# A change to a kernel

A Trainium2 kernel in Tile. Each change is traced through the code before it is run; then its result is given, and at the end why.

## The inputs

From the reference program:

~~~python
D_MODEL = 1024
BATCH = 1
SEQ = 256
DEPTH = 2
NORM_EPS = 1e-6
D_FF = 2816
CONV_CH = 1024
CONV_WIDTH = 31
SSM_D_INNER = 1024
SSM_HEAD_DIM = 64
SSM_HEADS = SSM_D_INNER // SSM_HEAD_DIM
SSM_GROUPS = 2
SSM_STATE = 128
SSM_CONV_WIDTH = 4
SSM_CHUNK = 128
SSM_XBC = SSM_D_INNER + 2 * SSM_GROUPS * SSM_STATE
HYB_IN_COLS = 2 * CONV_CH + SSM_D_INNER + SSM_XBC + SSM_HEADS
HYB_MIX_WIDTH = CONV_CH + SSM_D_INNER
ATTN_HEAD_DIM = 64
ATTN_HEADS = 8
DILATED_PATTERNS = ((128, 1), (512, 4), (2048, 16))
ATTN_GROUPS = len(DILATED_PATTERNS)
ATTN_BLOCK = 128
ATTN_QKV_COLS = 3 * ATTN_GROUPS * ATTN_HEADS * ATTN_HEAD_DIM
ATTN_OUT_WIDTH = ATTN_HEADS * ATTN_HEAD_DIM
N_EVEN = (DEPTH + 1) // 2
N_ODD = DEPTH // 2
kernel_name = 'hybrid_conv_ssd_dilated_attn_macaron'
_drawn_inputs = setup_inputs
def setup_inputs(seed: int = 0) -> dict:
    key = jax.random.key(seed)
    ks = jax.random.split(key, 20)
    def normal(k, shape, scale):
        return jax.random.normal(k, shape, jnp.float32) * scale
    x = normal(ks[0], (BATCH, SEQ, D_MODEL), 1.0)
    norm_g = 1.0 + normal(ks[1], (DEPTH, 6, D_MODEL), 0.05)
    ffn_w1 = normal(ks[2], (DEPTH, 2, D_MODEL, 2 * D_FF), D_MODEL ** -0.5)
    ffn_w2 = normal(ks[3], (DEPTH, 2, D_FF, D_MODEL), D_FF ** -0.5)
    hyb_w_in = normal(ks[4], (N_EVEN, D_MODEL, HYB_IN_COLS), D_MODEL ** -0.5)
    conv_dw_w = normal(ks[5], (N_EVEN, CONV_WIDTH, CONV_CH), CONV_WIDTH ** -0.5)
    conv_dw_b = normal(ks[6], (N_EVEN, CONV_CH), 0.02)
    conv_ln_g = 1.0 + normal(ks[7], (N_EVEN, CONV_CH), 0.05)
    conv_ln_b = normal(ks[8], (N_EVEN, CONV_CH), 0.02)
    ssm_conv_w = normal(ks[9], (N_EVEN, SSM_CONV_WIDTH, SSM_XBC), SSM_CONV_WIDTH ** -0.5)
    ssm_conv_b = normal(ks[10], (N_EVEN, SSM_XBC), 0.02)
    dt0 = jnp.exp(jax.random.uniform(ks[11], (N_EVEN, SSM_HEADS), jnp.float32, math.log(1e-3), math.log(1e-1)))
    ssm_dt_bias = dt0 + jnp.log(-jnp.expm1(-dt0))
    ssm_a_log = jnp.log(jax.random.uniform(ks[12], (N_EVEN, SSM_HEADS), jnp.float32, 1.0, 16.0))
    ssm_d = 1.0 + normal(ks[13], (N_EVEN, SSM_HEADS), 0.1)
    ssm_norm_g = 1.0 + normal(ks[14], (N_EVEN, SSM_D_INNER), 0.05)
    hyb_w_out = normal(ks[15], (N_EVEN, HYB_MIX_WIDTH, D_MODEL), HYB_MIX_WIDTH ** -0.5)
    attn_w_qkv = normal(ks[16], (N_ODD, D_MODEL, ATTN_QKV_COLS), D_MODEL ** -0.5)
    attn_w_o = normal(ks[17], (N_ODD, ATTN_OUT_WIDTH, D_MODEL), ATTN_OUT_WIDTH ** -0.5)
    return {'x': x, 'norm_g': norm_g, 'ffn_w1': ffn_w1, 'ffn_w2': ffn_w2, 'hyb_w_in': hyb_w_in, 'conv_dw_w': conv_dw_w, 'conv_dw_b': conv_dw_b, 'conv_ln_g': conv_ln_g, 'conv_ln_b': conv_ln_b, 'ssm_conv_w': ssm_conv_w, 'ssm_conv_b': ssm_conv_b, 'ssm_dt_bias': ssm_dt_bias, 'ssm_a_log': ssm_a_log, 'ssm_d': ssm_d, 'ssm_norm_g': ssm_norm_g, 'hyb_w_out': hyb_w_out, 'attn_w_qkv': attn_w_qkv, 'attn_w_o': attn_w_o}
def setup_inputs(seed=0):
    import zlib
    import numpy as np
    out = dict(_drawn_inputs(seed))
    spreads = {}
    factors = {'conv_ln_b': 5.765, 'ssm_conv_b': 2.676}
    for name, (base, spread) in spreads.items():
        noise = np.random.default_rng([zlib.crc32(name.encode()), seed]).standard_normal(out[name].shape)
        drawn = base * np.exp(spread * noise) if base else spread * noise
        out[name] = jnp.asarray(drawn.astype(out[name].dtype))
    for name, factor in factors.items():
        out[name] = (out[name] * factor).astype(out[name].dtype)
    return out
~~~

## The kernel

This version passes the check below. Parts that the changes do not touch are left out, as marked.

~~~python
from contextlib import ExitStack, contextmanager
import numpy as np
import concourse.bass as bass
import concourse.tile as tile
from concourse import mybir
from concourse._compat import with_exitstack
F32 = mybir.dt.float32
F32R = mybir.dt.float32r
BF16 = mybir.dt.bfloat16
AF = mybir.ActivationFunctionType
ALU = mybir.AluOpType
AX = mybir.AxisListType
PSUM = bass.MemoryType.PSUM
P = 128
D = 1024
DFF = 2816
SEQ = 256
NT = SEQ // P
KB = D // P
EPS = 1e-6
NCHUNK = DFF // 256
NEG = -1e30
DILATIONS = ((128, 1), (512, 4), (2048, 16))
RAW_BUFS = 2
W_BUFS = 6
AHEAD = 4
HURRY = 2000
LATE = 800
PIECE = 1024
FFN_BUFS = {"h": 8, "pr": 2, "pt": 4, "sg": 3, "a": 4, "w": 2, "t": 2}
HYB_BUFS = {"s": 14, "cv": 5, "pt": 4, "sg": 2, "a": 4, "w": 2, "t": 1, "c": 1}
ATT_BUFS = {"v": 4, "qk": 5, "s": 6, "pT": 3, "num": 2, "a": 4, "w": 2, "t": 2}
def _unit_a(cols512):
    a = cols512.reshape(KB, P, 512).transpose(1, 0, 2)
    return [a[:, 0:4].reshape(P, 2048), a[:, 4:8].reshape(P, 2048)]
def _unit_b(cols256):
    return [cols256.reshape(KB, P, 256).transpose(1, 0, 2).reshape(P, 2048)]
def _unit_k(rows256):
    return [rows256.reshape(2, P, D).transpose(1, 0, 2).reshape(P, 2048)]
def _ffn_units(w1, w2):
    def g(c):
        return w1[:, c * 256 : (c + 1) * 256]
    def u(c):
        return w1[:, DFF + c * 256 : DFF + (c + 1) * 256]
    def o(c):
        return _unit_k(w2[c * 256 : (c + 1) * 256])
# ... lines 47 to 59 left out
    def val(j):
        return w_in[:, j * 256 : (j + 1) * 256]
    def gate(j):
        return w_in[:, D + j * 256 : D + (j + 1) * 256]
# ... lines 64 to 77 left out
    def sec(s, g):
        a = s * 1536 + g * 512
        return w_qkv[:, a : a + 512]
# ... lines 81 to 91 left out
def _weight_units(i):
    w1, w2 = i["ffn_w1"], i["ffn_w2"]
    out = _ffn_units(w1[0, 0], w2[0, 0])
    out += _hyb_units(i["hyb_w_in"][0], i["hyb_w_out"][0])
    out += _ffn_units(w1[0, 1], w2[0, 1])
    out += _ffn_units(w1[1, 0], w2[1, 0])
    out += _attn_units(i["attn_w_qkv"][0], i["attn_w_o"][0])
    out += _ffn_units(w1[1, 1], w2[1, 1])
    return out
def _chan(a):
    k, c = a.shape
    return a.reshape(k, c // P, P).transpose(2, 1, 0).reshape(P, -1)
# ... lines 104 to 106 left out
    after = (p[:, None] > p[None, :]) * 1.0
    upto = (p[:, None] <= p[None, :]) * 1.0
    tabs = []
# ... lines 110 to 116 left out
C_ID, C_AFTER, C_UPTO, C_TAB = 0, P, 2 * P, 3 * P
N_TAB = 3 * 3 * P
N_CONST = C_TAB + N_TAB
H_DW, H_DB, H_LG, H_LB, H_SW, H_SB = 0, 248, 256, 264, 272, 320
N_CHAN = 332
class Kernel:
    def __init__(self, ctx, tc, x, weights, w_dt, gains, chan, heads, dt_bias, consts, out):
# ... lines 124 to 128 left out
        self.use_unit = 0
        self.units = {}
        self.bg = []
        pool = lambda name, bufs, **kw: ctx.enter_context(tc.tile_pool(name=name, bufs=bufs, **kw))
        self.raw = pool("raw", RAW_BUFS)
        self.wts = pool("wts", W_BUFS)
        self.across = pool("across", 8)
        self.gpool = pool("gpool", 2)
        self.small = pool("small", 12)
        self.keep = pool("keep", 1)
        nc = self.nc
        self.h = [self.keep.tile([P, D], F32, name=f"h{t}", tag=f"h{t}") for t in range(NT)]
        for t in range(NT):
            nc.sync.dma_start(out=self.h[t], in_=x[t * P : (t + 1) * P, :])
        cst = self.keep.tile([P, C_TAB], F32, name="cst", tag="cst")
        nc.sync.dma_start(out=cst, in_=consts[:, 0:C_TAB])
        self.cst, self.consts = cst, consts
        self.ident = cst[:, C_ID : C_ID + P]
        self.mhalf = self.keep.tile([P, 1], F32, name="mhalf", tag="mhalf")
        nc.gpsimd.memset(self.mhalf, -0.5)
        self.chan = self.keep.tile([P, N_CHAN], F32, name="chan", tag="chan")
        self.heads = self.keep.tile([P, 2, 16], F32, name="heads", tag="heads")
        self.dt_bias = self.keep.tile([16, 1], F32, name="dtb", tag="dtb")
        self.in_small = (chan, heads, dt_bias, w_dt)
    def nm(self, s):
        self.n += 1
        return f"{s}_{self.n}"
    def slot(self, shape, dt=F32, tag="s"):
        return self.phase_sb.tile(shape, dt, name=self.nm(tag), tag=tag, bufs=self.bufs[tag])
    @contextmanager
    def phase(self, name, bufs):
        self.bufs = bufs
        with self.tc.tile_pool(name=self.nm(name), bufs=1, reuse_waits="tile") as sb:
            with self.tc.tile_pool(name=self.nm(name), bufs=1, space=PSUM, reuse_waits="tile") as ps:
                self.phase_sb, self.phase_ps = sb, ps
                yield
    def sm(self, cols, tag=""):
        return self.small.tile([P, cols], F32, name=self.nm("m"), tag=f"m{cols}{tag}", bufs=4 if tag else 12)
    def ps(self, shape, tag="w"):
        return self.phase_ps.tile(shape, F32, name=self.nm("p" + tag), tag=tag, bufs=self.bufs[tag])
    def across_tile(self, tag, dt=F32, shape=(P, 512)):
        return self.across.tile(list(shape), dt, name=self.nm(tag), tag=tag, bufs=8 if tag == "x" else 2)
    def acc_tile(self):
        return [self.ps([P, 512], "a") for _ in range(2)]
    def gain(self, i):
        g = self.gpool.tile([P, D], F32, name=self.nm("g"), tag="g")
        self.nc.sync.dma_start(out=g, in_=self.gains[i : i + 1, :].partition_broadcast(P).rearrange("p a d -> p (a d)"))
        return g
    def split(self, hi, lo, src):
        self.nc.scalar.activation(hi, src, AF.Copy)
        self.nc.vector.tensor_tensor(out=lo, in0=src, in1=hi.bitcast(F32), op=ALU.subtract)
    def prefetch(self, upto):
        while self.next_unit < min(upto, self.weights.shape[0]):
            i = self.next_unit
            raw = self.raw.tile([P, 2048], F32, name=self.nm("raw"), tag="raw")
            self.nc.sync.dma_start(out=raw, in_=self.weights[i])
            hi = self.wts.tile([P, 2048], F32R, name=self.nm("wh"), tag="wh")
            lo = self.wts.tile([P, 2048], F32R, name=self.nm("wl"), tag="wl")
            with self.tc.high_priority(offset=-LATE):
                for c in range(0, 2048, PIECE):
                    self.split(hi[:, c : c + PIECE], lo[:, c : c + PIECE], raw[:, c : c + PIECE])
            self.units[i] = (hi, lo)
            self.next_unit += 1
    def unit(self, inner):
        i = self.use_unit
        self.use_unit += 1
        self.prefetch(i + 1 + AHEAD)
        hi, lo = self.units.pop(i)
        r = lambda a: a.rearrange("p (k n) -> p k n", n=inner)
        return r(hi), r(lo)
    def mm3(self, out, a, b, start, stop):
        mm = self.nc.tensor.matmul
        mm(out, a[0], b[0], start=start, stop=False)
        mm(out, a[0], b[1], start=False, stop=False)
        mm(out, a[1], b[0], start=False, stop=stop)
    def transposed_tile(self):
        pair = lambda: [self.across_tile("x", F32R, [P, NT, 2, P]) for _ in range(KB // 2)]
        return pair(), pair()
    def xa(self, xT, t, kb):
        return tuple(part[kb // 2][:, t, kb % 2, :] for part in xT)
    def xb(self, xT, kb):
        return tuple(part[kb // 2][:, :, kb % 2, :] for part in xT)
    def tok_major(self, ps_half, xT, t, units):
        for kb in range(KB):
            hi, lo = units[kb // 4]
            k = kb % 4
            self.mm3(ps_half, self.xa(xT, t, kb), (hi[:, k, :], lo[:, k, :]), kb == 0, kb == KB - 1)
    def feat_major(self, ps, xT, unit, blk):
        o = ps.rearrange("p (t n) -> p t n", t=NT)
        hi, lo = unit
        for kb in range(KB):
            w = tuple(a[:, kb, blk * P : (blk + 1) * P] for a in (hi, lo))
            x = self.xb(xT, kb)
            mm = self.nc.tensor.matmul
            mm(o, w[0], x[0], start=kb == 0, stop=False)
            mm(o, w[0], x[1], start=False, stop=False)
            mm(o, w[1], x[0], start=False, stop=kb == KB - 1)
    def acc_pairs(self, acc, lhs, unit, kk, start, stop):
        hi, lo = unit
        for hf in range(2):
            c = slice(hf * 512, (hf + 1) * 512)
            self.mm3(acc[hf], lhs, (hi[:, kk, c], lo[:, kk, c]), start, stop)
    def to_transposed(self, src, hi_of, lo_of, n):
        nc = self.nc
        for q in range(n // 4):
            ps = self.ps([P, 4, P], "t")
            for k in range(4):
                nc.tensor.transpose(ps[:, k, :], src[q][:, k * P : (k + 1) * P], self.ident)
            for j in range(2):
                nc.scalar.activation(hi_of(2 * q + j), ps[:, 2 * j : 2 * j + 2, :], AF.Copy)
            for j in range(2):
                nc.vector.tensor_tensor(out=lo_of(2 * q + j), in0=ps[:, 2 * j : 2 * j + 2, :], in1=hi_of(2 * q + j).bitcast(F32), op=ALU.subtract)
    def rstd(self, sums, eps, tag=""):
        nc = self.nc
        v = self.sm(1, tag)
        nc.vector.tensor_scalar(v, sums[:, 0:1], sums[:, 1:2], eps, ALU.add, ALU.add)
        r = self.sm(1, tag)
        nc.gpsimd.tensor_tensor(out=r, in0=v, in1=self.mhalf, op=ALU.pow)
        return r
    def sumsq(self, acc, src, scale):
        junk = self.gpool.tile([P, 512], BF16, name=self.nm("j"), tag="junk")
        self.nc.scalar.activation(junk, src, AF.Square, scale=scale, accum_out=acc)
    def post_pre(self, t, y, half, gpost, gpre, xT, last=False):
        with self.tc.high_priority(offset=HURRY):
            self._post_pre(t, y, half, gpost, gpre, xT, last)
    def _post_pre(self, t, y, half, gpost, gpre, xT, last):
        nc = self.nc
        f = 2.0 if half else 1.0
        h = self.h[t]
        hs = [slice(hf * 512, (hf + 1) * 512) for hf in range(2)]
        yg = [self.across_tile(f"y{t}") for _ in range(2)]
        if y is not None:
            ss = self.sm(2, t)
            for hf in range(2):
                self.sumsq(ss[:, hf : hf + 1], y[hf], f / 32.0)
                if hf == 1:
                    r = self.rstd(ss, f * f * EPS, t)
                nc.vector.tensor_tensor(out=yg[hf], in0=y[hf], in1=gpost[:, hs[hf]], op=ALU.mult)
        s2 = self.sm(2, t) if gpre is not None else None
        for hf in range(2):
            if y is not None:
                nc.vector.scalar_tensor_tensor(out=h[:, hs[hf]], in0=yg[hf], scalar=r, in1=h[:, hs[hf]], op0=ALU.mult, op1=ALU.add)
            if last:
                nc.sync.dma_start(out=self.out[t * P : (t + 1) * P, hs[hf]], in_=h[:, hs[hf]])
# ... lines 273 to 280 left out
        self.to_transposed(yg, lambda j: xT[0][j][:, t], lambda j: xT[1][j][:, t], KB)
    def gated_tok(self, xT, func, consume):
        nc = self.nc
        units = [[self.unit(512), self.unit(512)] for _ in range(2)]
        prods = []
        for t in range(NT):
            row = []
            for c in range(2):
                ps = self.ps([P, 512])
                self.tok_major(ps, xT, t, units[c])
                row.append(self.gate_mul(ps, func))
            prods.append(row)
        for c in range(2):
            pt = self.ps([P, NT, 2, P], "t")
            for t in range(NT):
                for b in range(2):
                    nc.tensor.transpose(pt[:, t, b, :], prods[t][c][:, b * P : (b + 1) * P], self.ident)
            consume(c, pt.rearrange("p t b n -> p b t n"))
    def gate_mul(self, ps, func, out=None):
        if out is None:
            out = self.slot([P, 256], tag="pt")
        sg = self.slot([P, 256], tag="sg")
        self.nc.scalar.activation(sg, ps[:, 0:256], func)
        self.nc.vector.tensor_tensor(out=out, in0=sg, in1=ps[:, 256:512], op=ALU.mult)
        return out
    def gated_feat(self, xT, func, tag):
        first, second = self.unit(256), self.unit(256)
        out = self.slot([P, 2, SEQ], tag=tag)
        for b in range(2):
            ps = self.ps([P, 512])
            self.feat_major(ps[:, 0:256], xT, first, b)
            self.feat_major(ps[:, 256:512], xT, second, b)
            self.gate_mul(ps, func, out[:, b, :])
        return out
    def ffn(self, xT, done):
        nc = self.nc
        hid = {}
        def hid_tile(c):
            hid[c] = tuple(self.slot([P, NT, 2, P], F32R, "h") for _ in range(2))
            return tuple(a.rearrange("p t b n -> p b t n") for a in hid[c])
        def consume(c, src):
            hi, lo = hid_tile(c)
            nc.scalar.activation(hi, src, AF.Copy)
            nc.vector.tensor_tensor(out=lo, in0=src, in1=hi.bitcast(F32), op=ALU.subtract)
        self.gated_tok(xT, AF.Silu, consume)
        acc = [None, None]
        def down(c, t, unit):
            if acc[t] is None:
                acc[t] = self.acc_tile()
            for b in range(2):
                self.acc_pairs(acc[t], (hid[c][0][:, t, b, :], hid[c][1][:, t, b, :]), unit, b, c == 0 and b == 0, c == NCHUNK - 1 and b == 1)
        for c in range(2, NCHUNK):
            pr = self.gated_feat(xT, AF.Silu, "pr")
            hi, lo = hid_tile(c)
            self.split(hi, lo, pr.rearrange("p b (t n) -> p b t n", t=NT))
            ready = [0, 1] if c == 2 else [c - 1] if c <= NCHUNK - 3 else []
            for d in ready:
                unit = self.unit(D)
                for t in range(NT):
# ... lines 340 to 345 left out
    def hybrid(self, xT, done):
        nc = self.nc
        chan = self.chan
        src_chan, src_heads, src_dtb, src_wdt = self.in_small
        glu = []
        def consume(c, src):
            g = self.slot([P, 2, SEQ], tag="cv")
            nc.scalar.activation(g.rearrange("p b (t n) -> p b t n", t=NT), src, AF.Copy)
            glu.append(g)
        self.gated_tok(xT, AF.Sigmoid, consume)
        for c in (2, 3):
            glu.append(self.gated_feat(xT, AF.Sigmoid, "cv"))
        def long_conv():
            out = []
            for j in range(4):
                acc = self.ps([P, 2, SEQ], "c")
                for b in range(2):
                    ct = 2 * j + b
                    w = chan[:, H_DW + ct * 31 : H_DW + ct * 31 + 31]
                    nc.scalar.activation(acc[:, b, :], glu[j][:, b, :], AF.Identity, bias=chan[:, H_DB + ct : H_DB + ct + 1], scale=w[:, 30:31])
                for s in range(1, 31):
                    for b in range(2):
                        w = chan[:, H_DW + (2 * j + b) * 31 + 30 - s :][:, 0:1]
                        nc.vector.scalar_tensor_tensor(out=acc[:, b, s:], in0=glu[j][:, b, : SEQ - s], scalar=w, in1=acc[:, b, s:], op0=ALU.mult, op1=ALU.add)
                o = self.slot([P, 2, SEQ], tag="cv")
                nc.scalar.activation(o, acc, AF.Copy)
                out += [o[:, 0, :], o[:, 1, :]]
            return out
# ... lines 374 to 389 left out
        pd, pt = self.ps([P, SEQ]), self.ps([P, NT * 16])
# ... lines 391 to 401 left out
        N = NT * 16
        xr = self.sm(N)
        nc.vector.tensor_copy(out=xr, in_=pt)
        V = nc.vector
# ... lines 406 to 421 left out
        after = self.cst[:, C_AFTER : C_AFTER + P]
        upto = self.cst[:, C_UPTO : C_UPTO + P]
        cb = self.slot([P, NT, 2, P])
        for t in range(NT):
            pc = self.ps([P, 2, P])
            for g in range(2):
                nc.tensor.matmul(pc[:, g, :], bT[:, g, t * P : (t + 1) * P], cT[:, g, t * P : (t + 1) * P], start=True, stop=True)
            V.tensor_tensor(out=cb[:, t], in0=pc, in1=upto.unsqueeze(1).to_broadcast([P, 2, P]), op=ALU.mult)
        pb, pg = self.ps([P, 2, P]), self.ps([P, 16])
        for g in range(2):
            nc.tensor.transpose(pb[:, g, :], bT[:, g, 0:P], self.ident)
        nc.tensor.matmul(pg, upto, a[:, 16:32], start=True, stop=True)
        b0 = self.slot([P, 2, P])
        V.tensor_copy(out=b0, in_=pb)
        grow = self.sm(16)
        nc.scalar.activation(grow, pg, AF.Exp, scale=-1.0)
        scale0 = self.sm(16)
        def decays(t, g):
            out = []
            for k in (2 * g, 2 * g + 1):
                am = self.slot([P, 4, P])
                nc.gpsimd.tensor_tensor(
                    out=am,
# ... lines 445 to 458 left out
            return out
        xs = [[None, None] for _ in range(NT)]
        for half in range(2):
            px = [self.ps([P, 512], "a") for _ in range(NT)]
            for j in (2 * half, 2 * half + 1):
                xc = xbc_pair(j)
                for b in range(2):
                    for t in range(NT):
                        c = (j % 2) * 2 + b
                        nc.tensor.transpose(px[t][:, c * P : (c + 1) * P], xc[:, b, t * P : (t + 1) * P], self.ident)
            for t in range(NT):
                xs[t][half] = self.slot([P, 512])
                nc.scalar.activation(xs[t][half], px[t], AF.Copy)
        def by_head(vec, n=8):
            return vec.unsqueeze(2).to_broadcast([P, n, 64])
        def heads_view(ap):
            return ap.rearrange("p (h c) -> p h c", c=64)
        zu = [[self.unit(512), self.unit(512)] for _ in range(2)]
        zs = []
        for t in range(NT):
            row = []
            for c in range(2):
                ps = self.ps([P, 512])
                self.tok_major(ps, xT, t, zu[c])
                z = self.across_tile(f"y{t}")
                nc.scalar.activation(z, ps, AF.Silu)
                row.append(z)
            zs.append(row)
        gy = self.gain(12)
        ybT = [[self.across_tile("x", F32R, [P, NT, 2, P]) for _ in range(4)] for _ in range(2)]
        st = [None, None]
        for t in range(NT):
            ss = self.sm(2)
            for g in range(2):
                hs = slice(8 * g, 8 * g + 8)
                lt = decays(t, g)
                y = xs[t][g]
                py = self.ps([P, 512], "a")
                for hh in range(8):
                    nc.tensor.matmul(py[:, hh * 64 : (hh + 1) * 64], lt[hh // 4][:, hh % 4, :], y[:, hh * 64 : (hh + 1) * 64], start=True, stop=True)
                if t == 0:
                    xk = self.slot([P, 512])
# ... lines 501 to 507 left out
                if t == 1:
                    po = self.ps([P, 512])
                    nc.tensor.matmul(po, cT[:, g, P : 2 * P], st[g], start=True, stop=True)
                    yo = self.slot([P, 512])
                    V.tensor_tensor(out=heads_view(yo), in0=heads_view(po), in1=by_head(grow[:, hs]), op=ALU.mult)
                    V.tensor_tensor(out=y, in0=y, in1=yo, op=ALU.add)
                V.tensor_tensor(out=y, in0=y, in1=zs[t][g], op=ALU.mult)
                self.sumsq(ss[:, g : g + 1], y, 1 / 32.0)
            r = self.rstd(ss, EPS)
            for g in range(2):
                V.scalar_tensor_tensor(out=xs[t][g], in0=xs[t][g], scalar=r, in1=gy[:, g * 512 : (g + 1) * 512], op0=ALU.mult, op1=ALU.mult)
            self.to_transposed(xs[t], lambda j: ybT[0][j][:, t], lambda j: ybT[1][j][:, t], KB)
        acc = [None] * NT
        def out_unit(src, j, t, unit, start, stop):
            for b in range(2):
                self.acc_pairs(acc[t], self.xa(src, t, 2 * j + b), unit, b, start and b == 0, stop and b == 1)
        for t in range(NT):
            acc[t] = self.acc_tile()
        for j in range(4):
            unit = self.unit(D)
            for t in range(NT):
                out_unit(ybT, j, t, unit, j == 0, False)
        hid = long_conv()
        cn = []
        for t in range(NT):
            s1 = self.sm(2)
            c = [self.slot([P, 512]) for _ in range(2)]
            for g in range(2):
                pl = self.ps([P, 512])
                for b in range(4):
                    nc.tensor.transpose(pl[:, b * P : (b + 1) * P], hid[4 * g + b][:, t * P : (t + 1) * P], self.ident)
                nc.scalar.activation(c[g], pl, AF.Identity, accum_out=s1[:, g : g + 1])
            nm = self.sm(1)
            V.tensor_scalar(nm, s1[:, 0:1], s1[:, 1:2], -1.0 / D, ALU.add, ALU.mult)
            s2 = self.sm(2)
            for g in range(2):
                V.tensor_scalar(c[g], c[g], nm, None, ALU.add)
                self.sumsq(s2[:, g : g + 1], c[g], 1 / 32.0)
            r = self.rstd(s2, EPS)
            for g in range(2):
                V.tensor_scalar(c[g], c[g], r, None, ALU.mult)
            cn.append(c)
        yaT = [[self.slot([P, NT, 2, P], F32R) for _ in range(4)] for _ in range(2)]
        for t in range(NT):
            for q in range(2):
                pl = self.ps([P, 4, P], "t")
                for k in range(4):
                    nc.tensor.transpose(pl[:, k, :], cn[t][q][:, k * P : (k + 1) * P], self.ident)
                for j in range(2):
                    sl = self.slot([P, 2, P])
                    for b in range(2):
                        k = 4 * q + 2 * j + b
                        nc.scalar.activation(sl[:, b, :], pl[:, 2 * j + b, :], AF.Silu, bias=chan[:, H_LB + k : H_LB + k + 1], scale=chan[:, H_LG + k : H_LG + k + 1])
                    self.split(yaT[0][2 * q + j][:, t], yaT[1][2 * q + j][:, t], sl)
        unit = self.unit(D)
        for t in range(NT):
            out_unit(yaT, 0, t, unit, False, False)
        tail = [(j, self.unit(D)) for j in (1, 2, 3)]
        for t in range(NT):
# ... lines 567 to 569 left out
    def load_small(self):
        nc = self.nc
        chan, heads, dtb, wdt = self.in_small
        nc.sync.dma_start(out=self.chan, in_=chan)
        nc.sync.dma_start(out=self.heads, in_=heads.partition_broadcast(P))
        nc.sync.dma_start(out=self.dt_bias, in_=dtb)
        raw = self.keep.tile([P, KB, 16], F32, name="wdt", tag="wdt")
        nc.sync.dma_start(out=raw, in_=wdt)
        self.wdt = tuple(self.keep.tile([P, KB, 16], F32R, name=n, tag=n) for n in ("wdth", "wdtl"))
        self.split(self.wdt[0], self.wdt[1], raw)
    def attention(self, xT, done):
        nc = self.nc
        V = nc.vector
        vs = [None] * 3
        tabs = self.phase_sb.tile([P, N_TAB], F32, name="tabs", tag="tabs", bufs=1)
        nc.sync.dma_start(out=tabs, in_=self.consts[:, C_TAB:])
        def values(groups):
            units = [[self.unit(512), self.unit(512)] for _ in groups]
            for t in range(NT):
                for i, g in enumerate(groups):
                    ps = self.ps([P, 512])
                    self.tok_major(ps, xT, t, units[i])
                    v = self.slot([P, 512], tag="v")
                    nc.scalar.activation(v, ps, AF.Copy)
                    vs[g] = (vs[g] or []) + [v]
        def proj(scale):
            tiles = []
            for _ in range(2):
                unit = self.unit(256)
                o = self.slot([P, 2, SEQ], tag="qk")
                for b in range(2):
                    ps = self.ps([P, SEQ])
                    self.feat_major(ps, xT, unit, b)
                    nc.scalar.activation(o[:, b, :], ps, AF.Copy, scale=scale)
                tiles.append(o)
            return tiles
        top = [None] * NT
        den = [None] * NT
        num = [None] * NT
        def softmax(g, qT, kT):
            probs = []
            for t in range(NT):
                nk = (t + 1) * P
                per = 4 // (t + 1)
                tab0 = g * 3 * P + (P if t else 0)
                tab = tabs[:, tab0 : tab0 + nk]
                mx = self.sm(8)
                tiles = {}
                mxv = mx.rearrange("p (b r) -> p b r", r=2)
                for i in range(4 // per):
                    ps = [self.ps([P, per, nk], "a") for _ in range(2)]
                    for j in range(per):
                        b = i * per + j
                        for r in range(2):
                            rows = slice(r * 64, r * 64 + 64)
                            q = qT[b // 2][rows, b % 2, t * P : (t + 1) * P]
                            k = kT[b // 2][rows, b % 2, 0:nk]
                            nc.tensor.matmul(ps[r][:, j, :], q, k, start=True, stop=True)
                    for r in range(2):
                        s = self.slot([P, per, nk])
                        for j in range(per):
                            hd = 2 * (i * per + j) + r
                            V.scalar_tensor_tensor(out=s[:, j, :], in0=tab, scalar=2.0 ** -(hd + 1), in1=ps[r][:, j, :], op0=ALU.mult, op1=ALU.add)
                            tiles[hd] = s[:, j, :]
                        V.tensor_reduce(out=mxv[:, i * per : (i + 1) * per, r], in_=s, axis=AX.X, op=ALU.max)
                if top[t] is not None:
                    V.tensor_tensor(out=mx, in0=mx, in1=top[t], op=ALU.max)
                nmx = self.sm(8)
                V.tensor_scalar(nmx, mx, -1.0, None, ALU.mult)
                old = None
                if top[t] is not None:
                    old = self.sm(8)
                    V.tensor_tensor(out=old, in0=top[t], in1=mx, op=ALU.subtract)
                    nc.scalar.activation(old, old, AF.Exp)
                sums = self.sm(8)
                for hd in range(8):
                    s = tiles[hd]
                    nc.scalar.activation(s, s, AF.Exp, bias=nmx[:, hd : hd + 1], accum_out=sums[:, hd : hd + 1])
                if old is not None:
                    nd = self.sm(8)
                    V.tensor_tensor(out=nd, in0=den[t], in1=old, op=ALU.mult)
                    V.tensor_tensor(out=nd, in0=nd, in1=sums, op=ALU.add)
                    den[t] = nd
                else:
                    den[t] = sums
                top[t] = mx
                probs.append((tiles, old))
            return probs
        def weigh(g, probs):
            for t in range(NT):
                tiles, old = probs[t]
                nb = t + 1
                pT = []
                for i in range(2 * nb):
                    ps = self.ps([P, 4, P], "t")
                    for j in range(4):
                        idx = i * 4 + j
                        hd, kb = idx // nb, idx % nb
                        nc.tensor.transpose(ps[:, j, :], tiles[hd][:, kb * P : (kb + 1) * P], self.ident)
                    s = self.slot([P, 4, P], tag="pT")
                    nc.scalar.activation(s, ps, AF.Copy)
                    pT.append(s)
                po = self.ps([P, 512], "a")
                for hd in range(8):
                    for kb in range(nb):
                        idx = hd * nb + kb
                        nc.tensor.matmul(po[:, hd * 64 : (hd + 1) * 64], pT[idx // 4][:, idx % 4, :], vs[g][kb][:, hd * 64 : (hd + 1) * 64], start=kb == 0, stop=kb == nb - 1)
                if num[t] is None:
                    num[t] = self.slot([P, 512], tag="num")
                    nc.scalar.activation(num[t], po, AF.Copy)
                else:
                    hv = num[t].rearrange("p (h c) -> p h c", c=64)
                    V.tensor_tensor(out=hv, in0=hv, in1=old.unsqueeze(2).to_broadcast([P, 8, 64]), op=ALU.mult)
                    V.tensor_tensor(out=num[t], in0=num[t], in1=po, op=ALU.add)
        values([0, 1])
        p = []
        for g in range(3):
            qT = proj(0.125)
            kT = proj(1.0)
            p.append(softmax(g, qT, kT))
            if g:
                weigh(g - 1, p[g - 1])
        values([2])
        weigh(2, p[2])
        oT = [[self.across_tile("x", F32R, [P, NT, 2, P]) for _ in range(2)] for _ in range(2)]
        for t in range(NT):
            r = self.sm(8)
            V.reciprocal(out=r, in_=den[t])
            hv = num[t].rearrange("p (h c) -> p h c", c=64)
            V.tensor_tensor(out=hv, in0=hv, in1=r.unsqueeze(2).to_broadcast([P, 8, 64]), op=ALU.mult)
            self.to_transposed([num[t]], lambda j: oT[0][j][:, t], lambda j: oT[1][j][:, t], 4)
        units = [self.unit(D) for _ in range(2)]
        for t in range(NT):
            acc = self.acc_tile()
            for j in range(2):
                for b in range(2):
                    self.acc_pairs(acc, self.xa(oT, t, 2 * j + b), units[j], b, j == 0 and b == 0, j == 1 and b == 1)
            done(t, acc)
    def run(self):
        stages = [
            (self.ffn, FFN_BUFS),
            (self.hybrid, HYB_BUFS),
            (self.ffn, FFN_BUFS),
            (self.ffn, FFN_BUFS),
            (self.attention, ATT_BUFS),
            (self.ffn, FFN_BUFS),
        ]
        xT = None
        for i, (stage, bufs) in enumerate(stages):
            half = stage == self.ffn
            with self.phase(stage.__name__, bufs):
                if xT is None:
                    xT = self.transposed_tile()
                    g = self.gain(0)
                    self.prefetch(2)
                    for t in range(NT):
                        self.post_pre(t, None, False, None, g, xT)
                    self.load_small()
                box = {}
                def done(t, y):
                    last = i == len(stages) - 1
                    if t == 0:
                        box["post"] = self.gain(2 * i + 1)
                        box["pre"] = None if last else self.gain(2 * i + 2)
                        box["x"] = None if last else self.transposed_tile()
                    self.post_pre(t, y, half, box["post"], box["pre"], box["x"], last=last)
                stage(xT, done)
                xT = box["x"]
@with_exitstack
def tile_hybrid_blocks(ctx: ExitStack, tc: tile.TileContext, *args):
    Kernel(ctx, tc, *args).run()
def kernel(**inputs):
    import concourse.bacc as bacc
    from concourse.bass_utils import run_bass_kernel_spmd
    i = {k: np.asarray(v) for k, v in inputs.items()}
    units = np.stack(_weight_units(i))
    arrays = {
        "x": i["x"].reshape(SEQ, D),
        "weights": units,
        "w_dt": i["hyb_w_in"][0][:, 4608:].reshape(KB, P, 16).transpose(1, 0, 2),
# ... lines 750 to 767 left out
    for name, a in arrays.items():
        feed[f"in_{name}"] = np.ascontiguousarray(a)
        args.append(nc.dram_tensor(f"in_{name}", a.shape, F32, kind="ExternalInput").ap())
    args.append(nc.dram_tensor("out_0", (SEQ, D), F32, kind="ExternalOutput").ap())
# ... lines 772 to 776 left out
~~~

## The check

Each version is built for the chip and then run in the instruction-level simulator with its race detector on. The run must end, and the outputs must be finite and agree with the reference within bounds. A version can fail by a data race, a semaphore race, a deadlock, NaN or inf, wrong values, a read of memory that it has not written, or a refusal by the build. The simulator fills memory that was never written with NaN and refuses most reads of bytes that still belong to an earlier tile. Tile gives a tile its slot at its first write; tiles of one tag take their slots in the order in which the code first writes them, while other ready work may be reordered; a deadlock over slots is found when the kernel is built. The race detector takes semaphore waits and drains, with what follows from them, as order. Queue order serves between TensorE's matmuls and transposes, except in the row-tile case below; on another engine it does not order a compute instruction's write after an earlier compute instruction's read, whatever the distance. It also counts as data races, when nothing orders them, two engines on one PSUM bank and 32-partition quadrant, reads included; two matmuls from different row tiles of one tiling mode into one bank and quadrant; and two Pool instructions in which different Q7 cores both read or both write the same 16 partitions, the cores being counted from each operand's start partition. A wait on an engine's compute instruction covers its earlier compute instructions. Most reads of SBUF or PSUM bytes last written under another tensor's name are refused, padding included.

## Change 1, to the kernel above

~~~diff
--- before.py
+++ after.py
@@ -1,4 +1,4 @@
-from contextlib import ExitStack, contextmanager
+from contextlib import ExitStack
 import numpy as np
 import concourse.bass as bass
 import concourse.tile as tile
@@ -27,9 +27,8 @@
 HURRY = 2000
 LATE = 800
 PIECE = 1024
-FFN_BUFS = {"h": 8, "pr": 2, "pt": 4, "sg": 3, "a": 4, "w": 2, "t": 2}
-HYB_BUFS = {"s": 14, "cv": 5, "pt": 4, "sg": 2, "a": 4, "w": 2, "t": 1, "c": 1}
-ATT_BUFS = {"v": 4, "qk": 5, "s": 6, "pT": 3, "num": 2, "a": 4, "w": 2, "t": 2}
+SB_BUFS = {"s": 10, "v": 4, "cv": 5, "pt": 4, "sg": 2, "x": 8, "y0": 2, "y1": 2}
+PS_BUFS = {"a": 4, "w": 2, "t": 1, "c": 1}
 def _unit_a(cols512):
     a = cols512.reshape(KB, P, 512).transpose(1, 0, 2)
     return [a[:, 0:4].reshape(P, 2048), a[:, 4:8].reshape(P, 2048)]
@@ -132,7 +131,8 @@
         pool = lambda name, bufs, **kw: ctx.enter_context(tc.tile_pool(name=name, bufs=bufs, **kw))
         self.raw = pool("raw", RAW_BUFS)
         self.wts = pool("wts", W_BUFS)
-        self.across = pool("across", 8)
+        self.slots = pool("slots", 1)
+        self.psum = pool("psum", 1, space=PSUM)
         self.gpool = pool("gpool", 2)
         self.small = pool("small", 12)
         self.keep = pool("keep", 1)
@@ -154,20 +154,11 @@
         self.n += 1
         return f"{s}_{self.n}"
     def slot(self, shape, dt=F32, tag="s"):
-        return self.phase_sb.tile(shape, dt, name=self.nm(tag), tag=tag, bufs=self.bufs[tag])
-    @contextmanager
-    def phase(self, name, bufs):
-        self.bufs = bufs
-        with self.tc.tile_pool(name=self.nm(name), bufs=1, reuse_waits="tile") as sb:
-            with self.tc.tile_pool(name=self.nm(name), bufs=1, space=PSUM, reuse_waits="tile") as ps:
-                self.phase_sb, self.phase_ps = sb, ps
-                yield
+        return self.slots.tile(shape, dt, name=self.nm(tag), tag=tag, bufs=SB_BUFS[tag])
     def sm(self, cols, tag=""):
         return self.small.tile([P, cols], F32, name=self.nm("m"), tag=f"m{cols}{tag}", bufs=4 if tag else 12)
     def ps(self, shape, tag="w"):
-        return self.phase_ps.tile(shape, F32, name=self.nm("p" + tag), tag=tag, bufs=self.bufs[tag])
-    def across_tile(self, tag, dt=F32, shape=(P, 512)):
-        return self.across.tile(list(shape), dt, name=self.nm(tag), tag=tag, bufs=8 if tag == "x" else 2)
+        return self.psum.tile(shape, F32, name=self.nm("p" + tag), tag=tag, bufs=PS_BUFS[tag])
     def acc_tile(self):
         return [self.ps([P, 512], "a") for _ in range(2)]
     def gain(self, i):
@@ -202,7 +193,7 @@
         mm(out, a[0], b[1], start=False, stop=False)
         mm(out, a[1], b[0], start=False, stop=stop)
     def transposed_tile(self):
-        pair = lambda: [self.across_tile("x", F32R, [P, NT, 2, P]) for _ in range(KB // 2)]
+        pair = lambda: [self.slot([P, NT, 2, P], F32R, "x") for _ in range(KB // 2)]
         return pair(), pair()
     def xa(self, xT, t, kb):
         return tuple(part[kb // 2][:, t, kb % 2, :] for part in xT)
@@ -228,10 +219,10 @@
         for hf in range(2):
             c = slice(hf * 512, (hf + 1) * 512)
             self.mm3(acc[hf], lhs, (hi[:, kk, c], lo[:, kk, c]), start, stop)
-    def to_transposed(self, src, hi_of, lo_of, n):
+    def to_transposed(self, src, hi_of, lo_of, n, banks="tc"):
         nc = self.nc
         for q in range(n // 4):
-            ps = self.ps([P, 4, P], "t")
+            ps = self.ps([P, 4, P], banks[q])
             for k in range(4):
                 nc.tensor.transpose(ps[:, k, :], src[q][:, k * P : (k + 1) * P], self.ident)
             for j in range(2):
@@ -256,7 +247,7 @@
         f = 2.0 if half else 1.0
         h = self.h[t]
         hs = [slice(hf * 512, (hf + 1) * 512) for hf in range(2)]
-        yg = [self.across_tile(f"y{t}") for _ in range(2)]
+        yg = [self.slot([P, 512], tag=f"y{t}") for _ in range(2)]
         if y is not None:
             ss = self.sm(2, t)
             for hf in range(2):
@@ -303,9 +294,9 @@
         self.nc.scalar.activation(sg, ps[:, 0:256], func)
         self.nc.vector.tensor_tensor(out=out, in0=sg, in1=ps[:, 256:512], op=ALU.mult)
         return out
-    def gated_feat(self, xT, func, tag):
+    def gated_feat(self, xT, func):
         first, second = self.unit(256), self.unit(256)
-        out = self.slot([P, 2, SEQ], tag=tag)
+        out = self.slot([P, 2, SEQ], tag="cv")
         for b in range(2):
             ps = self.ps([P, 512])
             self.feat_major(ps[:, 0:256], xT, first, b)
@@ -316,7 +307,7 @@
         nc = self.nc
         hid = {}
         def hid_tile(c):
-            hid[c] = tuple(self.slot([P, NT, 2, P], F32R, "h") for _ in range(2))
+            hid[c] = tuple(self.slot([P, NT, 2, P], F32R) for _ in range(2))
             return tuple(a.rearrange("p t b n -> p b t n") for a in hid[c])
         def consume(c, src):
             hi, lo = hid_tile(c)
@@ -330,7 +321,7 @@
             for b in range(2):
                 self.acc_pairs(acc[t], (hid[c][0][:, t, b, :], hid[c][1][:, t, b, :]), unit, b, c == 0 and b == 0, c == NCHUNK - 1 and b == 1)
         for c in range(2, NCHUNK):
-            pr = self.gated_feat(xT, AF.Silu, "pr")
+            pr = self.gated_feat(xT, AF.Silu)
             hi, lo = hid_tile(c)
             self.split(hi, lo, pr.rearrange("p b (t n) -> p b t n", t=NT))
             ready = [0, 1] if c == 2 else [c - 1] if c <= NCHUNK - 3 else []
@@ -354,7 +345,7 @@
             glu.append(g)
         self.gated_tok(xT, AF.Sigmoid, consume)
         for c in (2, 3):
-            glu.append(self.gated_feat(xT, AF.Sigmoid, "cv"))
+            glu.append(self.gated_feat(xT, AF.Sigmoid))
         def long_conv():
             out = []
             for j in range(4):
@@ -431,7 +422,7 @@
         for g in range(2):
             nc.tensor.transpose(pb[:, g, :], bT[:, g, 0:P], self.ident)
         nc.tensor.matmul(pg, upto, a[:, 16:32], start=True, stop=True)
-        b0 = self.slot([P, 2, P])
+        b0 = self.slot([P, 2, P], tag="pt")
         V.tensor_copy(out=b0, in_=pb)
         grow = self.sm(16)
         nc.scalar.activation(grow, pg, AF.Exp, scale=-1.0)
@@ -467,7 +458,7 @@
                         c = (j % 2) * 2 + b
                         nc.tensor.transpose(px[t][:, c * P : (c + 1) * P], xc[:, b, t * P : (t + 1) * P], self.ident)
             for t in range(NT):
-                xs[t][half] = self.slot([P, 512])
+                xs[t][half] = self.slot([P, 512], tag="v")
                 nc.scalar.activation(xs[t][half], px[t], AF.Copy)
         def by_head(vec, n=8):
             return vec.unsqueeze(2).to_broadcast([P, n, 64])
@@ -480,12 +471,12 @@
             for c in range(2):
                 ps = self.ps([P, 512])
                 self.tok_major(ps, xT, t, zu[c])
-                z = self.across_tile(f"y{t}")
+                z = self.slot([P, 512], tag=f"y{t}")
                 nc.scalar.activation(z, ps, AF.Silu)
                 row.append(z)
             zs.append(row)
         gy = self.gain(12)
-        ybT = [[self.across_tile("x", F32R, [P, NT, 2, P]) for _ in range(4)] for _ in range(2)]
+        ybT = [[self.slot([P, NT, 2, P], F32R, "x") for _ in range(4)] for _ in range(2)]
         st = [None, None]
         for t in range(NT):
             ss = self.sm(2)
@@ -516,7 +507,7 @@
             r = self.rstd(ss, EPS)
             for g in range(2):
                 V.scalar_tensor_tensor(out=xs[t][g], in0=xs[t][g], scalar=r, in1=gy[:, g * 512 : (g + 1) * 512], op0=ALU.mult, op1=ALU.mult)
-            self.to_transposed(xs[t], lambda j: ybT[0][j][:, t], lambda j: ybT[1][j][:, t], KB)
+            self.to_transposed(xs[t], lambda j: ybT[0][j][:, t], lambda j: ybT[1][j][:, t], KB, "tt")
         acc = [None] * NT
         def out_unit(src, j, t, unit, start, stop):
             for b in range(2):
@@ -531,7 +522,7 @@
         cn = []
         for t in range(NT):
             s1 = self.sm(2)
-            c = [self.slot([P, 512]) for _ in range(2)]
+            c = [self.slot([P, 512], tag="v") for _ in range(2)]
             for g in range(2):
                 pl = self.ps([P, 512])
                 for b in range(4):
@@ -554,7 +545,7 @@
                 for k in range(4):
                     nc.tensor.transpose(pl[:, k, :], cn[t][q][:, k * P : (k + 1) * P], self.ident)
                 for j in range(2):
-                    sl = self.slot([P, 2, P])
+                    sl = self.slot([P, 2, P], tag="pt")
                     for b in range(2):
                         k = 4 * q + 2 * j + b
                         nc.scalar.activation(sl[:, b, :], pl[:, 2 * j + b, :], AF.Silu, bias=chan[:, H_LB + k : H_LB + k + 1], scale=chan[:, H_LG + k : H_LG + k + 1])
@@ -581,8 +572,6 @@
         nc = self.nc
         V = nc.vector
         vs = [None] * 3
-        tabs = self.phase_sb.tile([P, N_TAB], F32, name="tabs", tag="tabs", bufs=1)
-        nc.sync.dma_start(out=tabs, in_=self.consts[:, C_TAB:])
         def values(groups):
             units = [[self.unit(512), self.unit(512)] for _ in groups]
             for t in range(NT):
@@ -596,7 +585,7 @@
             tiles = []
             for _ in range(2):
                 unit = self.unit(256)
-                o = self.slot([P, 2, SEQ], tag="qk")
+                o = self.slot([P, 2, SEQ], tag="cv")
                 for b in range(2):
                     ps = self.ps([P, SEQ])
                     self.feat_major(ps, xT, unit, b)
@@ -608,11 +597,12 @@
         num = [None] * NT
         def softmax(g, qT, kT):
             probs = []
+            tabs = self.slot([P, 3 * P])
+            nc.sync.dma_start(out=tabs, in_=self.consts[:, C_TAB + g * 3 * P : C_TAB + (g + 1) * 3 * P])
             for t in range(NT):
                 nk = (t + 1) * P
                 per = 4 // (t + 1)
-                tab0 = g * 3 * P + (P if t else 0)
-                tab = tabs[:, tab0 : tab0 + nk]
+                tab = tabs[:, t * P : t * P + nk]
                 mx = self.sm(8)
                 tiles = {}
                 mxv = mx.rearrange("p (b r) -> p b r", r=2)
@@ -661,12 +651,12 @@
                 nb = t + 1
                 pT = []
                 for i in range(2 * nb):
-                    ps = self.ps([P, 4, P], "t")
+                    ps = self.ps([P, 4, P], "tc"[i % 2])
                     for j in range(4):
                         idx = i * 4 + j
                         hd, kb = idx // nb, idx % nb
                         nc.tensor.transpose(ps[:, j, :], tiles[hd][:, kb * P : (kb + 1) * P], self.ident)
-                    s = self.slot([P, 4, P], tag="pT")
+                    s = self.slot([P, 4, P], tag="s")
                     nc.scalar.activation(s, ps, AF.Copy)
                     pT.append(s)
                 po = self.ps([P, 512], "a")
@@ -675,7 +665,7 @@
                         idx = hd * nb + kb
                         nc.tensor.matmul(po[:, hd * 64 : (hd + 1) * 64], pT[idx // 4][:, idx % 4, :], vs[g][kb][:, hd * 64 : (hd + 1) * 64], start=kb == 0, stop=kb == nb - 1)
                 if num[t] is None:
-                    num[t] = self.slot([P, 512], tag="num")
+                    num[t] = self.slot([P, 512], tag=f"y{t}")
                     nc.scalar.activation(num[t], po, AF.Copy)
                 else:
                     hv = num[t].rearrange("p (h c) -> p h c", c=64)
@@ -691,7 +681,7 @@
                 weigh(g - 1, p[g - 1])
         values([2])
         weigh(2, p[2])
-        oT = [[self.across_tile("x", F32R, [P, NT, 2, P]) for _ in range(2)] for _ in range(2)]
+        oT = [[self.slot([P, NT, 2, P], F32R, "x") for _ in range(2)] for _ in range(2)]
         for t in range(NT):
             r = self.sm(8)
             V.reciprocal(out=r, in_=den[t])
@@ -707,34 +697,30 @@
             done(t, acc)
     def run(self):
         stages = [
-            (self.ffn, FFN_BUFS),
-            (self.hybrid, HYB_BUFS),
-            (self.ffn, FFN_BUFS),
-            (self.ffn, FFN_BUFS),
-            (self.attention, ATT_BUFS),
-            (self.ffn, FFN_BUFS),
+            (self.ffn, True),
+            (self.hybrid, False),
+            (self.ffn, True),
+            (self.ffn, True),
+            (self.attention, False),
+            (self.ffn, True),
         ]
-        xT = None
-        for i, (stage, bufs) in enumerate(stages):
-            half = stage == self.ffn
-            with self.phase(stage.__name__, bufs):
-                if xT is None:
-                    xT = self.transposed_tile()
-                    g = self.gain(0)
-                    self.prefetch(2)
-                    for t in range(NT):
-                        self.post_pre(t, None, False, None, g, xT)
-                    self.load_small()
-                box = {}
-                def done(t, y):
-                    last = i == len(stages) - 1
-                    if t == 0:
-                        box["post"] = self.gain(2 * i + 1)
-                        box["pre"] = None if last else self.gain(2 * i + 2)
-                        box["x"] = None if last else self.transposed_tile()
-                    self.post_pre(t, y, half, box["post"], box["pre"], box["x"], last=last)
-                stage(xT, done)
-                xT = box["x"]
+        xT = self.transposed_tile()
+        g = self.gain(0)
+        self.prefetch(2)
+        for t in range(NT):
+            self.post_pre(t, None, False, None, g, xT)
+        self.load_small()
+        for i, (stage, half) in enumerate(stages):
+            box = {}
+            def done(t, y):
+                last = i == len(stages) - 1
+                if t == 0:
+                    box["post"] = self.gain(2 * i + 1)
+                    box["pre"] = None if last else self.gain(2 * i + 2)
+                    box["x"] = None if last else self.transposed_tile()
+                self.post_pre(t, y, half, box["post"], box["pre"], box["x"], last=last)
+            stage(xT, done)
+            xT = box["x"]
 @with_exitstack
 def tile_hybrid_blocks(ctx: ExitStack, tc: tile.TileContext, *args):
     Kernel(ctx, tc, *args).run()
~~~

### Trace

1. The hunks in order.
- The `contextmanager` import, `phase` and `across_tile` are removed. The three per-stage tables become `SB_BUFS` and `PS_BUFS`.
- The pool `across` gives way to kernel-long `slots` and `psum`. `slot` and `ps` draw from them.
- `transposed_tile`, `ybT` and `oT` take tag "x" (8). `yg` and `z` take "y0"/"y1" (2 each).
- `to_transposed` takes its PSUM tag from `banks[q]`, default "tc". The hybrid call passes "tt".
- `gated_feat` always uses "cv" (5). `hid_tile` moves from "h" (8) to "s" (10).
- Hybrid: "s" drops from 14 to 10. `b0` and `sl` go to "pt" (4), `xs` and `c` to "v" (4).
- Attention: `tabs` becomes a per-group [P, 384] tile of tag "s". `proj` goes to "cv". The `weigh` PSUM tiles alternate "t"/"c". `pT` goes to "s" and `num[t]` to `y{t}`.
- `run` loses the phases.

2. Space. PSUM: a 4 + w 2 + t 1 + c 1 = 8 banks, and every tile is at most 512 fp32, so it fits.
SBUF bytes per partition:
- raw 16384, wts 2×6×8192 = 98304.
- gpool: g 8192, junk 2048.
- keep: h 8192, cst 1536, chan 1328, heads 128, wdt 3×512, and two tiny tiles, about 12.8K.
- small: a few KiB.
- slots: s 20480, v 8192, cv 10240, pt 4096, sg 2048, x 16384, y 8192 = 69632.

The old hybrid phase held s 28672 + cv 10240 + pt 4096 + sg 2048 + across 24576 = 69632. The two totals are equal to the byte, so the peak does not grow.

3. Indices of `tabs`. Old start: `g*384 + (P if t else 0)`. New: the DMA offset `C_TAB + g*384` plus `t*P`. For t=0 that is columns 0:128, for t=1 columns 128:384 of 384. The values are the same, and the DMA writes all 384 columns under the new name before the first read.

4. Tag "s" in attention, counted in write order. `softmax` for t=0 has per=4, one trip of i, 2 score tiles. For t=1 it has per=2, two trips, 4 score tiles. With `tabs` that is 7 tiles per group. `weigh` takes 2 `pT` tiles for t=0 and 4 for t=1. The code order is softmax(0), softmax(1), weigh(0), softmax(2), weigh(1), `values([2])`, weigh(2). Ten slots are free at entry once the FFN's `hid` tiles are read by their down matmuls.
- #1 is tabs0; #2-3 are g0,t0 scores; #4-7 are g0,t1 scores.
- #8 is tabs1; #9-10 are g1,t0 scores. All ten slots have now been written.
- #11, the first g1,t1 score tile, needs a free slot. tabs0's last reader is the `scalar_tensor_tensor(... in0=tab ...)` of g0,t1, so #1 is released and #11 takes it.
- #12, the second g1,t1 score tile, needs another.

5. Which tile can release for #12?
- #8 (tabs1) is read by the ops that write #12-14, so it stays.
- #9-11 are read only in weigh(1).
- #2-7 are read last by `nc.tensor.transpose(ps[:, j, :], tiles[hd][...], self.ident)` in weigh(0).

Those transposes come later in the code but may be moved ahead as ready work, so they have to be followed.

6. The transposes of weigh(0). Trip t=0, i=0 writes `ps` of tag "tc"[0] = "t" with heads 0-3. Trip i=1 writes tag "c" with heads 4-7. `hd = 2 * (i * per + j) + r` puts the even heads in #2 and the odd heads in #3, so both tiles are read in both trips. Each of these two PSUM tags has one slot. The "t" slot is free once the preceding `to_transposed` has been evacuated, and "c" likewise. Both trips can therefore run without waiting on any `pT` copy, because two distinct banks are available. After these eight transposes #2 and #3 have no further reader. The suspicion that #12 blocks does not hold: #12 takes #2's slot and #13 takes #3's.

7. Tile #14, the last g1,t1 score tile, needs a third slot.
- Live tiles: #4-7, #8, #9-10, #11-13, ten in all.
- #8 is read by `in0=tab` in the very ops that write #14, so it cannot release first.
- #4-7 are read by the transposes of weigh(0), t=1. Their first trip needs a new `ps` of tag "t", whose single slot still holds the t=0, i=0 result.
- That tile releases only after `nc.scalar.activation(s, ps, AF.Copy)`, which is the first write of `pT` tile #15 of tag "s".
- The same holds for "c" and #16.
- Tiles of one tag are first written in code order, so #15 cannot be written before #14.

The cycle: #14 waits for a slot; a slot needs the t=1 transposes; they need bank "t"; bank "t" needs the write of #15; #15 comes after #14. No other "s" tile can release, since #9-13 wait for weigh(1), which needs the same two banks. In the passing version `pT` had its own tag with 3 slots, so the copy did not queue behind the score tiles. This is a deadlock over slots on every schedule.

8. Other attention tags. "cv" has 5 slots against 4 tiles per group, the count that "qk" had. "v": `values([0, 1])` fills 4, and `values([2])` waits for weigh(0), as before. `num[t]` takes one of two `y{t}` slots after the previous `yg` are released. In `done` the two new `yg` need both, and `num[t]` is released by the `to_transposed` that precedes the output matmuls, so that closes.

9. FFN. `hid` has 10 slots instead of 8, `pr` 5 instead of 2, `sg` 2 instead of 3. Each `sg` is read by the multiply right after its write, so two suffice. `gated_tok` uses "t" with one slot: `consume(0)` evacuates it before c=1. `to_transposed` with n=8 uses "t" then "c"; with n=4 only `banks[0]`.

10. Hybrid. "v": four `xs`, released by `to_transposed`, then four `c`. "pt": the four products of `gated_tok`, then `b0`, then `sl` tiles each read at once by `split`. `yaT` needs 8 of the 10 "s" slots. The remaining "s" users (`xbc_pair`, `decays`, `bT`, `cT`, `st`) lie in lines left out, so the pressure there is not counted. A shortage there would also be a slot deadlock.

11. The removed `phase` pools carried the `reuse_waits="tile"` waits between stages. Slot reuse inside one pool now goes through each tile's release, which depends on all its accessors.

12. Weighing. Space, indices and operands close. The cycle of step 7 rests on printed lines and the write order of tag "s", holds on every schedule, and is found when the kernel is built, before any simulation. The forecast is a deadlock among tile #14, bank "t" and `pT` #15.

Verdict before the run: it deadlocks (chance of passing: 6 in 100).

### Result

The version deadlocked.

~~~text
DeadlockException: Deadlock detected!
Tile g_1461_10686 (needed by I-10687, InstDMACopy from kernel.py::166) is waiting for a slot of tag 'g' of pool 'gpool' (bufs=2); all of that tag's slots are held by g_1249_8977, g_1250_8979.
Tile pt_1138_8312 (needed by I-8313, InstMatmult from kernel.py::658) is waiting for a slot of tag 't' of pool 'psum' (bufs=1); all of that tag's slots are held by pt_1132_8287.
Tile pc_1140_8319 (needed by I-8320, InstMatmult from kernel.py::658) is waiting for a slot of tag 'c' of pool 'psum' (bufs=1); all of that tag's slots are held by pc_1134_8294.
Tile s_1127_8265 (needed by I-8266, InstTensorScalarPtr from kernel.py::622) is waiting for a slot of tag 's' of pool 'slots' (bufs=10); all of that tag's slots are held by s_1077_7920, s_1078_7924, s_1081_7934, s_1082_7938, s_1109_8197, s_1113_8210, s_1114_8216, s_1122_8247, s_1123_8251, s_1126_8261.
Tile v_1216_8806 (needed by I-8807, InstActivation from kernel.py::582) is waiting for a slot of tag 'v' of pool 'slots' (bufs=4); all of that tag's slots are held by v_1035_7550, v_1037_7577, v_1039_7604, v_1041_7631.
Tile wh_1290_9109 (needed by I-9111, InstActivation from kernel.py::169) is waiting for a slot of tag 'wh' of pool 'wts' (bufs=6); all of that tag's slots are held by wh_1161_8483, wh_1167_8544, wh_1210_8767, wh_1213_8775, wh_1242_8937, wh_1245_8945.
Tile raw_1295_9123 (needed by I-9124, InstDMACopy from kernel.py::175) is waiting for a slot of tag 'raw' of pool 'raw' (bufs=2); all of that tag's slots are held by raw_1289_9107, raw_1292_9115.
If the tiles on a line above must be live at the same time, raise bufs= for their tag or give some of them another tag.
  line 758, in kernel: with tile.TileContext(nc) as tc:
~~~

## Trying a fix

Step 7 found this fault. The message's `s_1127_8265` is #14, refused by ten held "s" slots; `pt_1138_8312` and `pc_1140_8319` are the t=1 transposes, whose banks are held by `pt_1132_8287` and `pc_1134_8294`. The `pT` tiles need another tag, and "pt" is idle in attention.

~~~diff
--- before.py
+++ after.py
@@ -657,12 +657,13 @@
                         hd, kb = idx // nb, idx % nb
                         nc.tensor.transpose(ps[:, j, :], tiles[hd][:, kb * P : (kb + 1) * P], self.ident)
-                    s = self.slot([P, 4, P], tag="s")
-                    nc.scalar.activation(s, ps, AF.Copy)
-                    pT.append(s)
+                    for j in range(2):
+                        s = self.slot([P, 2, P], tag="pt")
+                        nc.scalar.activation(s, ps[:, 2 * j : 2 * j + 2, :], AF.Copy)
+                        pT.append(s)
                 po = self.ps([P, 512], "a")
                 for hd in range(8):
                     for kb in range(nb):
                         idx = hd * nb + kb
-                        nc.tensor.matmul(po[:, hd * 64 : (hd + 1) * 64], pT[idx // 4][:, idx % 4, :], vs[g][kb][:, hd * 64 : (hd + 1) * 64], start=kb == 0, stop=kb == nb - 1)
+                        nc.tensor.matmul(po[:, hd * 64 : (hd + 1) * 64], pT[idx // 2][:, idx % 2, :], vs[g][kb][:, hd * 64 : (hd + 1) * 64], start=kb == 0, stop=kb == nb - 1)
                 if num[t] is None:
                     num[t] = self.slot([P, 512], tag=f"y{t}")
~~~

The half tiles are 1024 bytes, so tag "pt" does not grow. The bank copies no longer queue behind #14, and two t=1 transpose trips free #4 and #5. Four halves recycle in the order of the `po` matmuls, and `po` gets an "a" bank once #11 is written. The remaining risk is a hidden race, or a slot shortage later in attention or in the last FFN. Chance of passing: 83 in 100.

The patched version passed the check.

The run confirms that the patched version builds and passes in the simulator; it was not run on a chip. The patch cures the fault by taking the bank copies off tag "s". The named risk did not appear. It gives up the change's shared tag for `pT`, and "pt" holds two full `pT` tiles' worth, where the first kernel's "pT" held three. No other printed place needs the same repair.

## Why change 1 failed

The check's rule decides it: tiles of one tag are first written in the order of the code. A bank copy whose target shares the score tiles' tag therefore queues behind every earlier score tile, even one that waits for that copy to empty the bank. Before the change `pT` had a tag of its own with 3 slots, so this rule put no copy behind a score tile.

On a chip. The build stops while the instructions are being ordered, so no program exists and nothing reaches a chip.

The trace in hindsight. The forecast of a deadlock was right, and steps 4, 6 and 7 decided it. Step 5's "#9-11 are read only in weigh(1)" is false: `tensor_reduce` and the `AF.Exp` activation in `softmax` read them too; weigh(1) holds their last read, so the count stands. Step 2's total of 69632 assumes 2048-byte "s" slots in left-out lines, and it compares with the hybrid phase only. The old attention phase, with `across`, comes to 70144, so the conclusion that the peak does not grow still holds. Step 10 left the hybrid "s" pressure open; the patched version keeps 10 slots and passes, so they suffice. Its claim that the remaining "s" users lie in lines left out is false in part: the `slot` calls of `cb`, `am` (in `decays`), `xk` and `yo` are printed and take tag "s". Step 11 rested on a guess about `reuse_waits="tile"`.

To carry over. When a change merges pool tags, number the merged tag's tiles in write order and check, for the first tile past `bufs` and for those after it, whether the release it needs depends on writing a later tile of the same tag. Follow that release through every other tag whose slots may all be held, such as a PSUM tag whose evacuation target now shares the merged tag.
